# A change to a kernel

A Trainium2 kernel in Tile. Each change is traced through the code before it is run; then its result is given, and at the end why.

## The inputs

From the reference program:

~~~python
D_MODEL = 1024
BATCH = 1
SEQ = 512
DEPTH = 2
N_A = DEPTH // 2
N_B = DEPTH - N_A
POOL_WINDOWS = (2, 4, 8, 16)
N_POOL_GROUPS = len(POOL_WINDOWS)
GROUP_CH = D_MODEL // N_POOL_GROUPS
HEAD_DIM = 64
N_Q_HEADS = D_MODEL // HEAD_DIM
N_KV_HEADS = 4
Q_PER_KV = N_Q_HEADS // N_KV_HEADS
WINDOW = 128
BLOCK = 128
ROPE_THETA = 10000.0
ATTN_SCALE = 1.0 / math.sqrt(HEAD_DIM)
NEG_INF = -1e30
D_FF = 2816
CONV_WIDTH = 3
RMS_EPS = 1e-6
N_MIXERS = 2
N_A_LAYERS = (DEPTH + 1) // 2
N_B_LAYERS = DEPTH // 2
NORM_EPS = 1e-5
D_FF_2 = 4 * D_MODEL
N_MOD = 6
S5_WIDTH = D_MODEL
S5_GROUP = 16
S5_GROUPS = S5_WIDTH // S5_GROUP
S5_STATE = 64
S5_CHUNK = 128
S5_DT_MIN = 0.001
S5_DT_MAX = 0.1
M2_D_INNER = 2 * D_MODEL
M2_HEADDIM = 64
M2_HEADS = M2_D_INNER // M2_HEADDIM
M2_GROUPS = 4
M2_HPG = M2_HEADS // M2_GROUPS
M2_STATE = 128
M2_CONV = 4
M2_CHUNK = 128
M2_CONV_DIM = M2_D_INNER + 2 * M2_GROUPS * M2_STATE
M2_IN_DIM = M2_D_INNER + M2_CONV_DIM + M2_HEADS
M2_DT_MIN = 0.001
def setup_inputs(seed=0):
    out = dict(first_inputs(seed))
    for name, value in second_inputs(seed + 1).items():
        if name != "x":
            out[name + "_2"] = value
    return out
def setup_inputs(seed=0):
    import zlib
    import numpy as np
    out = dict(_drawn_inputs(seed))
    spreads = {}
    factors = {'ffn_conv_b': 3.481,
     'norm_mix_g_2': 5.718,
     'norm_mlp_g_2': 3.869,
     's5_lambda_re_2': 64.0,
     's5_lambda_im_2': 64.0,
     's5_log_dt_2': 64.0,
     's5_b_re_2': 64.0,
     's5_b_im_2': 64.0,
     's5_c_re_2': 64.0,
     's5_c_im_2': 64.0,
     's5_b_glu_2': 8.0,
     'm2_conv_b_2': 43.194,
     'm2_d_2': 52.16,
     'm2_norm_g_2': 25.917}
    for name, (base, spread) in spreads.items():
        noise = np.random.default_rng([zlib.crc32(name.encode()), seed]).standard_normal(out[name].shape)
        drawn = base * np.exp(spread * noise) if base else spread * noise
        out[name] = jnp.asarray(drawn.astype(out[name].dtype))
    for name, factor in factors.items():
        out[name] = (out[name] * factor).astype(out[name].dtype)
    return out
~~~

## The kernel

This version passes the check below. Parts that the changes do not touch are left out, as marked.

~~~python
import math
from contextlib import ExitStack
import numpy as np
import concourse.bass as bass
import concourse.tile as tile
from concourse import mybir
from concourse._compat import with_exitstack
from concourse.masks import make_identity
F32 = mybir.dt.float32
F32R = mybir.dt.float32r
I32 = mybir.dt.int32
AF = mybir.ActivationFunctionType
ALU = mybir.AluOpType
AX = mybir.AxisListType
PSUM = bass.MemoryType.PSUM
DRAM = bass.MemoryType.DRAM
P = 128
S = 512
WC = 1024
D = 1024
KD = D // P
F1 = 2816
JF = F1 // P
F2 = 4096
SSD_P = 600
ATT_P = 400
ALL = ("pool", "ffn0", "attn", "ffn1", "s5", "mlp0", "ssd", "mlp1", "final")
MAGIC = 1.5 * 2.0 ** 23
LN2 = (0.693145751953125, 1.428606765330187e-06)
TWO_PI = (6.28125, 0.0019350051879882812, 3.0199159819567e-07)
ROPE_FREQ = (1.0 / np.power(np.float32(10000.0), np.arange(0, 64, 2, dtype=np.float32) / np.float32(64))).astype(np.float32)
VECS = [
    ("mix_pre_g", 16), ("mix_post_g", 16), ("pool_scale", 8), ("kv_norm_g", 8),
    ("ffn_pre_g", 16), ("ffn_post_g", 16), ("ffn_conv_b", 88), ("ffn_conv_w", 264),
    ("c_2", 8), ("norm_mix_g_2", 16), ("norm_mlp_g_2", 16), ("s5_b_glu_2", 16),
    ("ada_b_2", 96), ("m2_conv_b_2", 24), ("m2_conv_w_2", 96), ("m2_norm_g_2", 16),
]
def f(ap):
    return ap.bitcast(F32)
@with_exitstack
def net_kernel(ctx: ExitStack, tc: tile.TileContext, I: dict, out: bass.AP, parts=ALL):
    nc = tc.nc
    V, A, G, T = nc.vector, nc.scalar, nc.gpsimd, nc.tensor
    cst = ctx.enter_context(tc.tile_pool(name="cst", bufs=1))
    xp = ctx.enter_context(tc.tile_pool(name="xp", bufs=1))
    wp = ctx.enter_context(tc.tile_pool(name="wp", bufs=4))
    hp = ctx.enter_context(tc.tile_pool(name="hp", bufs=2 * KD))
    ap = ctx.enter_context(tc.tile_pool(name="ap", bufs=32))
    tp = ctx.enter_context(tc.tile_pool(name="tp", bufs=14))
    psm = ctx.enter_context(tc.tile_pool(name="psm", bufs=4, space=PSUM))
    psn = ctx.enter_context(tc.tile_pool(name="psn", bufs=1, space=PSUM))
    uid = [0]
    def nm(s):
        uid[0] += 1
        return f"{s}_{uid[0]}"
    def at(s="a", dt=F32):
        return ap.tile([P, S], dt, tag="a", name=nm(s))
    def tt(s="t", dt=F32):
        return tp.tile([P, S], dt, tag="t", name=nm(s))
    def ht(s="h", dt=F32R):
        return hp.tile([P, S], dt, tag="h", name=nm(s))
    def psmm():
        return psm.tile([P, 512], F32, tag="mm", name=nm("mm"))
    FULL = (0, S)
    HALVES = ((0, S // 2), (S // 2, S))
    ident = cst.tile([P, P], F32, name="ident")
    make_identity(nc, ident)
    ones = cst.tile([P, P], F32, name="ones")
    V.memset(ones, 1.0)
    eps1 = cst.tile([P, 1], F32, name="eps1")
    V.memset(eps1, 1e-6)
    eps2 = cst.tile([P, 1], F32, name="eps2")
    V.memset(eps2, 1e-5)
    mod = cst.tile([P, 96], F32, name="mod")
    cond = cst.tile([P, KD], F32, name="cond")
    cond_set = []
    nrow = sum(n for _, n in VECS)
    vec = cst.tile([P, nrow], F32, name="vec")
    voff = {}
    r = 0
    for name, n in VECS:
        voff[name] = r
        r += n
    def load_vecs(tiles=None):
        for t0 in range(0, nrow, P):
            if tiles is not None and t0 // P not in tiles:
                continue
            t1 = min(t0 + P, nrow)
            rt = tt("rt")[:, :P]
            for name, n in VECS:
                o = voff[name]
                a, b = max(o, t0), min(o + n, t1)
                if a < b:
                    flat = I[name]
# ... lines 95 to 103 left out
    def vc(name, i):
        o = voff[name] + i
        return vec[:, o:o + 1]
    def md(i, m, k):
        c = i * 48 + m * 8 + k
        return mod[:, c:c + 1]
    xT = [xp.tile([P, S], F32, name=f"x{k}") for k in range(KD)]
    def load_x():
        with tc.tile_pool(name="xld", bufs=4) as xld:
            src = I["x"].rearrange("b (t p) d -> (b t) p d", p=P)
            xt = []
            for t in range(4):
                a = xld.tile([P, D], F32, tag="xld", name=nm("xld"))
# ... lines 117 to 123 left out
    def wchunk(src, perm=False, gain=None):
        _, a, b = src.shape
        n = a * b
        st = wp.tile([P, WC], F32, tag="ws", bufs=3, name=nm("ws"))
        hi = wp.tile([P, WC], F32R, tag="wh", name=nm("wh"))
        lo = wp.tile([P, WC], F32R, tag="wl", name=nm("wl"))
# ... lines 130 to 143 left out
        return r3(hi), r3(lo)
    def chunks(W, k0, nk, c0, ncol=256, kmax=4, gain=None, **kw):
        for k in range(0, nk, kmax):
            n = min(kmax, nk - k)
            r = (k0 + k) * P
            yield wchunk(W[r:r + n * P, c0:c0 + ncol].rearrange("(k p) n -> p k n", p=P),
                         gain=gain and (gain[0], gain[1] + k), **kw) + (k, n)
    def mm3(ps, wh, wl, xh, xl, first, last):
        T.matmul(ps, wh, xh, start=first, stop=False)
        T.matmul(ps, wh, xl, start=False, stop=False)
        T.matmul(ps, wl, xh, start=False, stop=last)
    def mm_chunk(ps, ch, q, xh, xl, nk, span):
        wh, wl, k0, n = ch
        qs, ts = slice(q * P, (q + 1) * P), slice(*span)
        for k in range(n):
            mm3(ps, wh[:, k, qs], wl[:, k, qs], xh[k0 + k][:, ts], xl[k0 + k][:, ts],
                k0 + k == 0, k0 + k == nk - 1)
    def project(W, k0, nk, c0, tiles, xh, xl, evac, **kw):
        for n in range(tiles[0], tiles[1], 2):
            ps = [psmm(), psmm()]
            for ch in chunks(W, k0, nk, c0 + n * P, **kw):
                for q in range(2):
                    mm_chunk(ps[q], ch, q, xh, xl, nk, FULL)
            for q in range(2):
                evac(n + q, ps[q], FULL)
    class Held:
        def __init__(self, W, k0, nk, c0, tiles):
            self.a, self.tiles, self.ch = (W, k0, nk, c0), tiles, {}
        def run(self, hf, xh, xl, evac, span=None):
            W, k0, nk, c0 = self.a
            for n in range(self.tiles[0], self.tiles[1], 2):
                if n not in self.ch:
                    self.ch[n] = list(chunks(W, k0, nk, c0 + n * P))
                ps = psmm()
                for q in range(2):
                    for ch in self.ch[n]:
                        mm_chunk(ps[:, 256 * q:256 * q + 256], ch, q, xh, xl, nk, HALVES[hf])
                for q in range(2):
                    evac(n + q, ps[:, 256 * q:256 * q + 256], HALVES[hf])
    class Halved:
        def __init__(self, srcs):
            self.srcs = srcs
            self.ps = None
        def load(self):
            self.ch = [list(chunks(*s[:4], **s[4])) for s in self.srcs]
        def run(self, hf, xh, xl):
            if self.ps is None:
                self.ps = [[psmm() for _ in range(s[4].get("ncol", 256) // P)] for s in self.srcs]
            for s, chs, ps in zip(self.srcs, self.ch, self.ps):
                for q, p_ in enumerate(ps):
                    for ch in chs:
                        mm_chunk(p_[:, slice(*HALVES[hf])], ch, q, xh, xl, s[2], HALVES[hf])
    class Norm:
        def __init__(self):
            self.acc = {}
            self.seen = set()
        def add(self, tile_, span, eng):
            a, b = span
            if eng not in self.acc:
                self.acc[eng] = tt("acc")
            dst = self.acc[eng][:, a:b]
            fresh = [(eng, a) not in self.seen, (eng, b) not in self.seen]
            if (eng, a) not in self.seen:
                self.seen.add((eng, a))
                if span == FULL:
                    self.seen.add((eng, HALVES[1][0]))
                A.activation(dst, tile_[:, a:b], AF.Square)
            else:
                sq = tt("sq")
                A.activation(sq[:, a:b], tile_[:, a:b], AF.Square)
                eng.tensor_tensor(dst, dst, sq[:, a:b], ALU.add)
        def rs(self, span, eps, out=None):
            a, b = span
            nb = (b - a) // P
            accs = list(self.acc.values())
            ps = psn.tile([P, 512], F32, tag="n", name=nm("pn"))
            for j in range(nb):
                for i, acc in enumerate(accs):
                    T.matmul(ps[:, j * P:(j + 1) * P], acc[:, a + j * P:a + (j + 1) * P], ones,
                             start=i == 0, stop=i == len(accs) - 1)
            sr = cst.tile([P, 4], F32, tag="nsr", bufs=2, name=nm("sr"))
            A.activation(sr[:, :nb], ps.rearrange("p (j n) -> p j n", n=P)[:, :nb, 0], AF.Sqrt, bias=eps, scale=1.0 / D)
            V.reciprocal(sr[:, :nb], sr[:, :nb])
            dg = tt("dg")
            for j in range(nb):
                V.tensor_scalar(dg[:, j * P:(j + 1) * P], ident, sr[:, j:j + 1], None, ALU.mult)
            if nb == 2:
                p2 = ps[:, 256:]
            else:
                p2 = psn.tile([P, 512], F32, tag="n", name=nm("pn"))
            for j in range(nb):
                T.matmul(p2[:, j * P:(j + 1) * P], ones, dg[:, j * P:(j + 1) * P], start=True, stop=True)
            out = tt("rs") if out is None else out
            A.activation(out[:, a:b], p2[:, :b - a], AF.Copy)
            return out
    def split_to(hi, lo, src, span):
        ts = slice(*span)
        A.activation(hi[:, ts], src, AF.Copy)
        V.tensor_tensor(lo[:, ts], src, f(hi[:, ts]), ALU.subtract)
    def split(src, new):
        hi, lo = new("hi", F32R), new("lo", F32R)
        split_to(hi, lo, src, FULL)
        return hi, lo
    class PreNorm:
        def __init__(self, norm, eps, gain=None, modulate=None):
            self.norm, self.eps, self.gain, self.modulate = norm, eps, gain, modulate
            self.h = None
            if modulate is not None:
                i, m, gname = modulate
                self.gs = cst.tile([P, KD], F32, tag="gs", bufs=2, name=nm("gs"))
                c = i * 48 + (m + 1) * 8
                go = voff[gname] + 8 * i
                V.scalar_tensor_tensor(self.gs, mod[:, c:c + 8], 1.0, vec[:, go:go + 8], ALU.add, ALU.mult)
        def run(self, span):
            if self.h is None:
                self.h = [(ht(), ht()) for _ in range(KD)]
            ts = slice(*span)
            rs = self.norm.rs(span, self.eps)
            for k in range(KD):
                u = tt("u")[:, ts]
                if self.gain is not None:
                    V.scalar_tensor_tensor(u, xT[k][:, ts], vc(self.gain[0], self.gain[1] + k), rs[:, ts],
                                           ALU.mult, ALU.mult)
                else:
                    (G if k % 2 else V).tensor_tensor(u, xT[k][:, ts], rs[:, ts], ALU.mult)
                if self.modulate is not None:
                    i, m, _ = self.modulate
                    V.tensor_scalar(u, u, self.gs[:, k:k + 1], md(i, m, k), ALU.mult, ALU.add)
                split_to(self.h[k][0], self.h[k][1], u, span)
        @property
        def hi(self):
            return [h[0] for h in self.h]
        @property
        def lo(self):
            return [h[1] for h in self.h]
    def engs(k):
        return G if k % 2 else V
    def post_add(ft, sq, gname, g0, span, nxt):
        ts = slice(*span)
        rs = sq.rs(span, eps1)
        for k in range(KD):
            u = tt("u")[:, ts]
            V.scalar_tensor_tensor(u, ft[k][:, ts], vc(gname, g0 + k), rs[:, ts], ALU.mult, ALU.mult)
            engs(k).tensor_tensor(xT[k][:, ts], xT[k][:, ts], u, ALU.add)
            nxt.add(xT[k], span, engs(k))
    def reduce_angle(a, k):
        V.tensor_scalar(k, a, 1.0 / (2 * math.pi), MAGIC, ALU.mult, ALU.add)
        V.tensor_scalar(k, k, MAGIC, None, ALU.subtract)
        for c in TWO_PI:
            V.scalar_tensor_tensor(a, k, -c, a, ALU.mult, ALU.add)
# ... lines 294 to 306 left out
    def ada_units(pool, i):
# ... lines 308 to 312 left out
        for cb in range(12):
            acc = None
            for k in range(KD):
                st = pool.tile([P, 512], F32, tag="as", bufs=2, name=nm("as"))
                nc.sync.dma_start(st, I["ada_w_2"][i][k * P:(k + 1) * P, cb * 512:(cb + 1) * 512])
                if k == 0:
                    acc = pool.tile([P, 512], F32, tag="aa", bufs=1, name=nm("aa"))
# ... lines 320 to 324 left out
            ps = psn.tile([P, 512], F32, tag="n", name=nm("pn"))
# ... lines 326 to 331 left out
    def s5_tables(pool, dr):
        pr, pi = (pool.tile([P, 9, 64], F32, name=nm("s5k")) for _ in range(2))
        cr, ci = (pool.tile([P, 64], F32, name=nm("s5k")) for _ in range(2))
        sg = pool.tile([P, 1], F32, name="s5sg")
# ... lines 336 to 343 left out
        mats = s5_mats(pool, dr, pr, pi, vr, vi, cr, ci, sg, buf[3:])
        next(mats)
        for n in range(8):
            s5_phasors(dr, n, step, sg, buf)
            yield
            for _ in range(3):
                next(mats)
                yield
        yield from mats
    def s5_powers(pool, dr, pr, pi, cr, ci, sg, step):
        def sm(name):
            return pool.tile([P, 64], F32, name=nm(name))
# ... lines 356 to 368 left out
        def scr():
            t, o = tt("scr"), iter((0, 64, 128))
            return lambda d: t[:, (lambda i: slice(i, i + 64))(next(o))].bitcast(d)
        exp_exact(dt, scr())
        G.memset(sg[:64], -1.0)
# ... lines 374 to 407 left out
        def cmul(orr, oi, ar, ai, br, bi, tmp):
            V.tensor_tensor(orr, ar, br, ALU.mult)
            V.tensor_tensor(tmp, ai, bi, ALU.mult)
            V.tensor_tensor(orr, orr, tmp, ALU.subtract)
            V.tensor_tensor(oi, ar, bi, ALU.mult)
            V.tensor_tensor(tmp, ai, br, ALU.mult)
            V.tensor_tensor(oi, oi, tmp, ALU.add)
# ... lines 415 to 452 left out
    def s5_mats(pool, dr, pr, pi, vr, vi, cr, ci, sg, buf):
# ... lines 454 to 457 left out
        dg = pool.tile([16, 64], F32, name="s5dg")
# ... lines 459 to 463 left out
        def load(gb):
            g8 = slice(8 * gb, 8 * gb + 8)
            bs = pool.tile([P, 2, 8, 16], F32, tag="bs", bufs=1, name=nm("bs"))
            for e, (u, v) in enumerate(((bre, bim), (bim, bre))):
                nc.sync.dma_start(bs[:64, e], u[g8].rearrange("g p h -> p g h"))
                nc.sync.dma_start(bs[64:, e], v[g8].rearrange("g p h -> p g h"))
            cs = pool.tile([P, 2, 2, 64], F32, tag="cs", bufs=1, name=nm("cs"))
            for e, (u, v) in enumerate(((cre, cim), (cim, cre))):
                nc.sync.dma_start(cs[:, e, 0], u[g8].rearrange("g h p -> (g h) p"))
                nc.sync.dma_start(cs[:, e, 1], v[g8].rearrange("g h p -> (g h) p"))
            return bs, cs
        nxt = load(0)
        yield
        for gb in range(8):
# ... lines 478 to 482 left out
            cc = pool.tile([P, 2, 8, 16], F32, tag="cc", bufs=1, name=nm("cc"))
# ... lines 484 to 486 left out
            b0 = pool.tile([P, 8, 16], F32, tag="b0", bufs=2, name=nm("b0"))
            b1 = pool.tile([P, 8, 16], F32, tag="b1", bufs=1, name=nm("b1"))
# ... lines 489 to 500 left out
            for hf in range(2):
# ... lines 502 to 504 left out
                cp = pool.tile([P, 4, 9, 16], F32, tag="cp", bufs=2, name=nm("cp"))
# ... lines 506 to 519 left out
    def s5_store(pool, dr, gb, hf, cp, vp, b0, dg):
# ... lines 521 to 535 left out
        dd = pool.tile([16, 4, 16], F32, tag="dd", bufs=1, name=nm("dd"))
# ... lines 537 to 540 left out
    def s5_toeplitz(pool, dr):
        for n in range(8):
            g8 = slice(8 * n, 8 * n + 8)
            tz = pool.tile([P, 8, P], F32, tag="tz", bufs=2, name=nm("tz"))
            for s in range(8):
                j = (8 - s) * 16
                nc.sync.dma_start(tz[16 * s:16 * s + 16], dr["kflat"][g8, :, j:j + P].rearrange("g h j -> h g j"))
            yield
            th = pool.tile([P, 8, P], F32, tag="th", bufs=1, name=nm("th"))
            A.activation(th.rearrange("p g (h t) -> p g t h", h=16), tz.rearrange("p g (t h) -> p g t h", t=8), AF.Copy)
            nc.scalar.dma_start(dr["tab"][n][:, 3072:], th.rearrange("p g j -> p (g j)"))
            yield
    class Layer:
        def __init__(self, pre, load, head, body, tail, chain, lead=1500):
            self.pre, self.load, self.head, self.body, self.tail, self.chain = pre, load, head, body, tail, chain
            self.lead = lead
    def seam(before, after):
        nxt = Norm()
        pre = after.pre(nxt)
        for hf in range(2):
            before.tail(hf, nxt)
            with tc.high_priority(offset=1500):
                before.chain(HALVES[hf], nxt)
                pre.run(HALVES[hf])
        after.load()
        after.head(0, pre)
        after.head(1, pre)
# ... lines 568 to 570 left out
    def pool_layer(fp):
        ft, sq, dh, dl, ch, xt, xr, band = [], Norm(), [], [], [], [], [], []
        ss = fp.tile([P, 8], F32, name="ss")
        rs = fp.tile([P, 4], F32, name="rstm")
        def start():
# ... lines 576 to 582 left out
            for gi in range(4):
                w = 2 << gi
                B = ht("band", F32)[:, :3 * P].rearrange("p (i t) -> p i t", i=3)
# ... lines 586 to 605 left out
        def banded(hf):
            ho = HALVES[hf][0]
            for t in (2 * hf, 2 * hf + 1):
                a = at("xr"), at("xr")
# ... lines 610 to 617 left out
            for k in range(KD):
                B = band[k // 2]
# ... lines 620 to 638 left out
        def tail_(hf, nxt):
            banded(hf)
            a, b = HALVES[hf]
            for n in range(0, KD, 2):
                ps = psmm()
                wh, wl = ch[n // 4]
                for q in range(2):
                    qs = slice(q * P, (q + 1) * P)
                    o = ps[:, 256 * q:256 * q + 256]
                    for k in range(2):
                        kw = n % 4 + k
                        mm3(o, wh[:, kw, qs], wl[:, kw, qs], dh[n + k][:, a:b], dl[n + k][:, a:b], k == 0, k == 1)
                    if hf == 0:
                        ft.append(tt("f") if n + q < 4 else at("f"))
# ... lines 653 to 656 left out
    def ffn_layer(l, phases):
        win, wout = I["ffn_w_in"][l], I["ffn_w_out"][l]
        S_ = {"ah": [], "al": [], "ft": [], "sq": Norm()}
        hd = Halved([(win, 0, KD, 0, {}), (win, 0, KD, F1, {})])
        tl = Held(wout, phases[-1][0], phases[-1][1] - phases[-1][0], 0, (0, 8))
        def conv(t, ps, col):
            wv = lambda i: vc("ffn_conv_w", 3 * 44 * l + 44 * i + col)
            A.activation(t, ps, AF.Identity, bias=vc("ffn_conv_b", 44 * l + col), scale=wv(2))
            V.scalar_tensor_tensor(t[:, 1:], ps[:, :S - 1], wv(1), t[:, 1:], ALU.mult, ALU.add)
            V.scalar_tensor_tensor(t[:, 2:], ps[:, :S - 2], wv(0), t[:, 2:], ALU.mult, ALU.add)
        def glu(j, pg, pv):
            tg, tv = tt("tg"), tt("tv")
            conv(tg, pg, j)
            A.activation(tg, tg, AF.Gelu_apprx_tanh)
            conv(tv, pv, JF + j)
            V.tensor_tensor(tv, tv, tg, ALU.mult)
            hi, lo = split(tv, at)
            S_["ah"].append(hi)
            S_["al"].append(lo)
        def head(hf, pre):
            S_["pre"] = pre
            hd.run(hf, pre.hi, pre.lo)
            if hf:
                for q in range(2):
                    glu(q, hd.ps[0][q], hd.ps[1][q])
        def down(n, ps, span, first, last):
            ts = slice(*span)
            ft = S_["ft"]
            if first:
                ft.append(at("f"))
                A.activation(ft[n], ps, AF.Copy)
            else:
                V.tensor_tensor(ft[n][:, ts], ft[n][:, ts], ps, ALU.add)
                if last:
                    S_["sq"].add(ft[n], span, engs(n))
        def body_():
            hh, hl = S_["pre"].hi, S_["pre"].lo
            bg[0](3)
            for ph, (j0, j1) in enumerate(phases):
                for j in range(j0 if ph else 2, j1, 2):
                    pp = [psmm() for _ in range(4)]
                    cg = chunks(win, 0, KD, j * P)
                    cv = chunks(win, 0, KD, F1 + j * P)
                    for _ in range(2):
                        for i, src in enumerate((cg, cv)):
                            ch = next(src)
                            for q in range(2):
                                mm_chunk(pp[2 * i + q], ch, q, hh, hl, KD, FULL)
                    for q in range(2):
                        glu(j + q, pp[q], pp[2 + q])
                    bg[0](3)
                if ph < len(phases) - 1:
                    def evac(n, ps, span):
                        down(n, ps, span, ph == 0, False)
                        bg[0](1)
                    project(wout, j0, j1 - j0, 0, (0, 8), S_["ah"], S_["al"], evac)
                    S_["ah"], S_["al"] = [], []
        def tail_(hf, nxt):
            tl.run(hf, S_["ah"], S_["al"], lambda n, ps, span: down(n, ps, span, False, True))
        return Layer(lambda nxt: PreNorm(nxt, eps1, gain=("ffn_pre_g", 8 * l)), hd.load, head, body_, tail_,
                     lambda span, nxt: post_add(S_["ft"], S_["sq"], "ffn_post_g", 8 * l, span, nxt))
    def attention_layer(cp, pa):
        S_ = {"ft": [], "sq": Norm()}
        wo = I["w_o"][0]
        C = {}
        ob = {}
        def load():
            fr = cp.tile([1, P], F32, name="fr")
# ... lines 725 to 727 left out
            sgn = cp.tile([P, 1], F32, name="sgn")
            for r in range(4):
                G.memset(sgn[32 * r:32 * r + 32], 1.0 if r % 2 else -1.0)
            pf = pa.tile([P, 4, 256], F32, tag="sc", name="pf")
            T.matmul(pf[:, 0, :P], fr, ones[0:1, :], start=True, stop=True)
            frc = cp.tile([P, 1], F32, name="frc")
# ... lines 734 to 746 left out
            mask = cp.tile([P, 256], F32, name="mask")
# ... lines 748 to 752 left out
            snk = cp.tile([P, 16], F32, name="snk")
# ... lines 754 to 759 left out
        def rope(dst, ps, hf):
            qs, t2 = tt("qs"), tt("t2")
            v = lambda a: a.rearrange("p (j t) -> p j t", j=2)
            cs, sn = (C[i][:, slice(*HALVES[hf])].unsqueeze(1).broadcast_to([P, 2, 256]) for i in ("cos", "sin"))
            for r in range(4):
                o = 32 * (r ^ 1)
                A.activation(qs[32 * r:32 * r + 32], ps[o:o + 32], AF.Copy)
            V.tensor_tensor(v(dst), v(ps), cs, ALU.mult)
            V.tensor_tensor(v(t2), v(qs), sn, ALU.mult)
            V.tensor_tensor(dst, dst, t2, ALU.add)
        def pair_half(W, c0, gain, hf):
            ps = psmm()
            chs = list(chunks(W, 0, KD, c0, gain=gain))
            for q in range(2):
                for ch in chs:
                    mm_chunk(ps[:, 256 * q:256 * q + 256], ch, q, S_["pre"].hi, S_["pre"].lo, KD, HALVES[hf])
                if q == 0:
                    yield ps
        def keys_values(hf):
# ... lines 779 to 782 left out
            for n in range(2):
                for h in range(2):
                    for e in range(2):
                        A.activation(C["kz"][2 * n + h][e][64 * e:64 * e + 64, slice(*HALVES[hf])],
                                     kr[64 * h:64 * h + 64, 256 * n:256 * n + 256], AF.Copy, scale=0.125)
            for ps in pair_half(I["w_kv"], 256, ("kv_norm_g", 0), hf):
# ... lines 789 to 799 left out
        def q_proj(g, th):
            for ps in pair_half(I["w_q"][0], g * 256, ("mix_pre_g", 8), th):
                yield
            C["q", g, th] = tt("qr")
            rope(C["q", g, th], ps, th)
        def o_proj(th):
# ... lines 806 to 808 left out
            for n in range(0, KD, 2):
                ps = psmm()
                chs = list(chunks(wo, 0, KD, n * P))
                for q in range(2):
                    o = ps[:, 256 * q:256 * q + 256]
                    if n + q:
                        yield
                    for ch in chs:
                        mm_chunk(o, ch, q, hi, lo, KD, (0, 256))
                    if th == 0:
                        ft.append(at("f"))
                    A.activation(ft[n + q][:, slice(*HALVES[th])], o, AF.Copy)
                    S_["sq"].add(ft[n + q], HALVES[th], engs(q))
        def head(hf, pre):
            S_["pre"] = pre
            if hf == 0:
                for gen in (keys_values(0), q_proj(0, 0)):
                    for _ in gen:
                        pass
        def body_():
            st = {}
            def scores(g, n):
                k0 = 0 if n else P
                nk = 256 - k0
                sc = pa.tile([P, 4, 256], F32, tag="sc", name=nm("sc"))
                for r in range(4):
                    T.matmul(sc[:, r, k0:], C["q", g, n // 2][:, 256 * (r // 2) + (n % 2) * P:256 * (r // 2) + (n % 2 + 1) * P],
                             C["kz"][g][r % 2][:, n * P - P + k0:n * P + P], start=True, stop=True)
                s = cp.tile([P, 4, 256], F32, tag="s", bufs=4, name=nm("s"))
                V.tensor_tensor(s[:, :, k0:], sc[:, :, k0:],
                                C["mask"][:, k0:].unsqueeze(1).broadcast_to([P, 4, nk]), ALU.add)
                sm = cp.tile([P, 4, 4], F32, tag="st", bufs=4, name=nm("st"))
                m, es, rd, su = (sm[:, i, :] for i in range(4))
                V.tensor_reduce(m, s[:, :, k0:], AX.X, ALU.max)
                sk = C["snk"][:, 4 * g:4 * g + 4]
                V.tensor_tensor(m, m, sk, ALU.max)
                V.tensor_tensor(es, sk, m, ALU.subtract)
                V.tensor_scalar(m, m, -1.0, None, ALU.mult)
                for r in range(4):
                    A.activation(s[:, r, k0:], s[:, r, k0:], AF.Exp, bias=m[:, r:r + 1], accum_out=su[:, r:r + 1])
                A.activation(es, es, AF.Exp)
                V.tensor_tensor(rd, su, es, ALU.add)
                V.reciprocal(rd, rd)
                G.tensor_tensor(s[:, :, k0:], s[:, :, k0:], rd.unsqueeze(2).broadcast_to([P, 4, nk]), ALU.mult)
                st[g, n] = s
            def turn(g, n):
# ... lines 855 to 866 left out
            def values(g, n):
# ... lines 868 to 871 left out
                po = (psn.tile([P, 512], F32, tag="n", name=nm("po")) if n % 2 else
                      pa.tile([P, 512], F32, tag="po", name=nm("po")))
                for i, (hf, pT) in enumerate(pts):
                    T.matmul(po, C["v2"][n - 1 + hf][:, g].rearrange("p e d -> p (e d)"),
                             pT.rearrange("p r q -> p (r q)"), start=i == 0, stop=i == len(pts) - 1)
# ... lines 877 to 886 left out
            def filler():
                for it in list(work_):
                    if it[1] <= done:
                        if next(it[0], order) is order:
                            work_.remove(it)
                        return
# ... lines 893 to 906 left out
        def tail_(hf, nxt):
            if hf:
                for _ in o_proj(1):
                    pass
        return Layer(lambda nxt: PreNorm(nxt, eps1), load, head, body_, tail_,
                     lambda span, nxt: post_add(S_["ft"], S_["sq"], "mix_post_g", 8, span, nxt), lead=4000)
    def mlp_layer(i):
        w1, w2 = I["mlp_w1_2"][i], I["mlp_w2_2"][i]
        S_ = {"ah": [], "al": []}
        hd = Halved([(w1, 0, KD, 0, {}), (w1, 0, KD, 256, {})])
        tl = Held(w2, 3 * KD, KD, 0, (4, 8))
        def up(n, ps, span):
            r = tt("r")
            A.activation(r, ps, AF.Relu)
            G.tensor_tensor(r, r, r, ALU.mult)
            hi, lo = split(r, at)
            S_["ah"].append(hi)
            S_["al"].append(lo)
            bg[0](1)
        def head(hf, pre):
            S_["pre"] = pre
            hd.run(hf, pre.hi, pre.lo)
            if hf:
                for p_ in range(2):
                    for q in range(2):
                        up(2 * p_ + q, hd.ps[p_][q], FULL)
        def down(n, ps, span, nxt=None):
            ts = slice(*span)
            V.scalar_tensor_tensor(xT[n][:, ts], ps, md(i, 5, n), xT[n][:, ts], ALU.mult, ALU.add)
            if nxt is not None:
                nxt.add(xT[n], span, engs(n))
            bg[0](1)
        def body_():
            for q in range(4):
                if q:
                    S_["ah"], S_["al"] = [], []
                project(w1, 0, KD, q * 1024, (0 if q else 4, 8), S_["pre"].hi, S_["pre"].lo, up)
                if q < 3:
                    project(w2, q * KD, KD, 0, (0, 8), S_["ah"], S_["al"], down)
        def tail_(hf, nxt):
            ev = lambda n, ps, span: down(n, ps, span, nxt)
            if hf == 0:
                project(w2, 3 * KD, KD, 0, (0, 4), S_["ah"], S_["al"], ev)
            tl.run(hf, S_["ah"], S_["al"], ev)
        return Layer(lambda nxt: PreNorm(nxt, eps2, modulate=(i, 3, "norm_mlp_g_2")), hd.load, head, body_, tail_,
                     lambda span, nxt: None)
    def s5_layer(dr, pool, pa):
        S_ = {"gh": [None] * KD, "gl": [None] * KD}
# ... lines 955 to 958 left out
        def tabs(n):
            if n < KD:
                vt[n] = [at("vt") for _ in range(2)]
                for i in range(2):
                    nc.gpsimd.dma_start(vt[n][i], dr["tab"][n][:, 1024 + 512 * i:1536 + 512 * i])
                rot[n] = [at("rot") for _ in range(2)]
                for i in range(2):
                    nc.gpsimd.dma_start(rot[n][i], dr["tab"][n][:, 512 * i:512 * i + 512])
        def ctabs(n):
            if n < KD:
                ct[n] = pool.tile([P, 2, 8, P], F32, tag="ct", bufs=2, name=nm("ct"))
                nc.gpsimd.dma_start(ct[n].rearrange("p i g j -> p (i g j)"), dr["tab"][n][:, 2048:])
        def u_out(n, ps):
            usc = tt("usc")
            A.activation(usc.rearrange("p (s c) -> p s c", s=8), ps.rearrange("p (c s) -> p s c", s=8), AF.Copy)
            nc.scalar.dma_start(dr["u"][n].rearrange("s (h g c) -> (h g) s c", h=16, g=8),
                                usc.rearrange("p (s c) -> p s c", s=8))
            U[n] = at("U")
            nc.gpsimd.dma_start(U[n], dr["u"][n].rearrange("s (h j) -> (s h) j", h=16))
        def swapped(src):
            sw = tt("sw")
            A.activation(sw[:64], src[64:], AF.Copy)
            A.activation(sw[64:], src[:64], AF.Copy)
            return sw
        def states(n):
# ... lines 984 to 989 left out
            pv = pa.tile([P, 512], F32, tag="pv", bufs=2, name=nm("pv"))
# ... lines 991 to 1008 left out
        def outputs(n):
            py = pa.tile([P, 512], F32, tag="py", bufs=1, name=nm("py"))
            for g in range(8):
                w = min(P, 512 - g * 64)
                o = py[:, g * 64:g * 64 + w]
                T.matmul(o, ct[n][:, 1, g], U[n][:, g * 64:g * 64 + w], start=True, stop=False)
                T.matmul(o, ct[n][:, 0, g], xs[n][:, g * 64:g * 64 + w], start=False, stop=True)
            ct.pop(n), U.pop(n), xs.pop(n)
            ys = tt("ys")
            A.activation(ys, py, AF.Copy)
            nc.scalar.dma_start(dr["y"][n].rearrange("g (j c) -> j g c", c=64), g3(ys))
        def gelu(n):
            yf = tt("yf")
            nc.gpsimd.dma_start(yf, dr["y"][n].rearrange("g (h j) -> (g h) j", h=16))
            A.activation(yf, yf, AF.Gelu_apprx_tanh)
            nat = yf.rearrange("p (s c) -> p c s", s=8)
            hi, lo = at("gh", F32R), at("gl", F32R)
            c3 = lambda a: a.rearrange("p (c s) -> p c s", s=8)
            A.activation(c3(hi), nat, AF.Copy)
            V.tensor_tensor(c3(lo), nat, f(c3(hi)), ALU.subtract)
            S_["gh"][n], S_["gl"][n] = hi, lo
        def load():
            hd.load()
            tabs(0)
            ctabs(0)
            tabs(1)
        def head(hf, pre):
            S_["pre"] = pre
            hd.run(hf, pre.hi, pre.lo)
            if hf:
                for j in range(4):
                    u_out(j, hd.ps[j // 2][j % 2])
        def glu_mm(pp, chs, ks):
            for i in range(2):
                for ch in chs[i]:
                    wh, wl, k0, n = ch
                    for q in range(2):
                        for k in range(n):
                            if k0 + k in ks:
                                qs = slice(q * P, (q + 1) * P)
                                mm3(pp[2 * i + q], wh[:, k, qs], wl[:, k, qs], S_["gh"][k0 + k], S_["gl"][k0 + k],
                                    k0 + k == 0, k0 + k == KD - 1)
        def glu(n, pv, pg, span, nxt=None):
            ts = slice(*span)
            sgm = tt("sgm")[:, ts]
            A.activation(sgm, pg, AF.Sigmoid, bias=vc("s5_b_glu_2", KD + n))
            V.scalar_tensor_tensor(sgm, pv, vc("s5_b_glu_2", n), sgm, ALU.add, ALU.mult)
            V.scalar_tensor_tensor(xT[n][:, ts], sgm, md(0, 2, n), xT[n][:, ts], ALU.mult, ALU.add)
            if S_["nxt"] is not None:
                S_["nxt"].add(xT[n], span, engs(n))
        def body_():
            hh, hl = S_["pre"].hi, S_["pre"].lo
            ps = {}
            for j in range(2, KD + 4):
                if 4 <= j < KD:
                    if j % 2 == 0:
                        chs = list(chunks(win, 0, KD, j * P, perm=True))
                    ps[j] = psmm()
                    for ch in chs:
                        mm_chunk(ps[j], ch, j % 2, hh, hl, KD, FULL)
                    u_out(j, ps.pop(j))
                if j == KD:
# ... lines 1071 to 1084 left out
        def tail_(hf, nxt):
            S_["nxt"] = nxt
            gh, gl = S_["gh"], S_["gl"]
            if hf == 0:
# ... lines 1089 to 1091 left out
                for n in (2, 4):
                    pp = [psmm() for _ in range(4)]
                    cv, cg = chunks(wg, 0, KD, n * P), chunks(wg, 0, KD, D + n * P)
                    for _ in range(2):
                        for i, src in enumerate((cv, cg)):
                            ch = next(src)
                            for q in range(2):
                                mm_chunk(pp[2 * i + q], ch, q, gh, gl, KD, FULL)
                    for q in range(2):
                        glu(n + q, pp[q], pp[2 + q], FULL)
# ... lines 1102 to 1104 left out
            for i in range(2):
                for q in range(2):
                    for ch in S_["wg"][i]:
                        mm_chunk(pp[i][:, 256 * q:256 * q + 256], ch, q, gh, gl, KD, HALVES[hf])
            for q in range(2):
                glu(6 + q, pp[0][:, 256 * q:256 * q + 256], pp[1][:, 256 * q:256 * q + 256], HALVES[hf])
        return Layer(lambda nxt: PreNorm(nxt, eps2, modulate=(0, 0, "norm_mix_g_2")), load, head, body_, tail_,
                     lambda span, nxt: None)
    def ssd_layer(pool, dpool, pa):
        win, wout = I["m2_w_in_2"][0], I["m2_w_out_2"][0]
        S_ = {"nxt": None}
# ... lines 1116 to 1119 left out
        C = {}
        Y = {}
        h8 = lambda a: a.rearrange("p (r d) -> p r d", r=8)
        def pb():
            return pa.tile([P, 512], F32, tag="b", bufs=3, name=nm("pb"))
        def load():
            tri = pool.tile([P, P], F32, name="tri")
# ... lines 1127 to 1129 left out
            dtb = pool.tile([P, 1], F32, name="dtb")
            alog = pool.tile([P, 1], F32, name="alog")
# ... lines 1132 to 1134 left out
            dv = pool.tile([P, 32], F32, name="dv")
            nc.sync.dma_start(dv, I["m2_d_2"].broadcast_to([P, 32]))
            na = pool.tile([P, 1], F32, name="na")
            exp_exact(alog, lambda d: pool.tile([P, 1], d, tag="sa", bufs=3, name=nm("sa")))
# ... lines 1139 to 1141 left out
        def sm(name):
            return pool.tile([P, P], F32, tag=name, name=nm(name))
        def steps_dt(pd):
# ... lines 1145 to 1151 left out
            it = iter(sc)
            exp_exact(e, lambda d: next(it)[:, :P].bitcast(d))
            z1, z2, q = (t[:, P:2 * P] for t in sc)
            V.tensor_scalar(z1, e, 2.0, None, ALU.add)
# ... lines 1156 to 1168 left out
            acd = dpool.tile([P, P], F32, name="acd")
# ... lines 1170 to 1173 left out
            pt = pb()
            for i, a in enumerate((dt, acs, e)):
                T.transpose(pt[:, i * P:(i + 1) * P], a, ident)
            tmaj = pool.tile([P, 3, P], F32, name="tmaj")
            V.tensor_copy(tmaj, pt[:, :3 * P].rearrange("p (i j) -> p i j", i=3))
            eac = pool.tile([P, P], F32, name="eac")
# ... lines 1180 to 1182 left out
        def conv_silu2(dst, ps, ct):
            t, th = tt("cv"), tt("th")
            wv = lambda i: vc("m2_conv_w_2", 24 * i + ct)
            A.activation(t, ps, AF.Identity, bias=vc("m2_conv_b_2", ct), scale=wv(3))
            for i in (1, 2, 3):
                V.scalar_tensor_tensor(t[:, i:], ps[:, :S - i], wv(3 - i), t[:, i:], ALU.mult, ALU.add)
            A.activation(th, t, AF.Tanh, scale=0.5)
            V.scalar_tensor_tensor(dst, th, 1.0, t, ALU.add, ALU.mult)
        def bc_evac(g, pb_, pc_):
            bf, cf, bt = at("bf"), at("cf"), at("bt")
            conv_silu2(bf, pb_, 16 + g)
            conv_silu2(cf, pc_, 20 + g)
            pt = pb()
            for c in range(4):
                T.transpose(pt[:, c * P:(c + 1) * P], bf[:, c * P:(c + 1) * P], ident)
            A.activation(bt, pt, AF.Copy, scale=0.5)
            Y[g] = dict(bf=bf, cf=cf, bt=bt)
        def proj_bc(g):
            hh, hl = S_["pre"].hi, S_["pre"].lo
            ps = []
            for c0 in (bc0 + g * P, cc0 + g * P):
                ps.append(psmm())
                for ch in chunks(win, 0, KD, c0, **kw8):
                    mm_chunk(ps[-1], ch, 0, hh, hl, KD, FULL)
                yield
            bc_evac(g, *ps)
        def proj_x(g):
            hh, hl = S_["pre"].hi, S_["pre"].lo
            xs = Y[g]["xs"] = [at("xs") for _ in range(4)]
            for n in (0, 2):
                ps = [psmm(), psmm()]
                for ch in chunks(win, 0, KD, 2048 + g * 512 + n * P):
                    for q in range(2):
                        mm_chunk(ps[q], ch, q, hh, hl, KD, FULL)
                    yield
                for q in range(2):
# ... lines 1219 to 1229 left out
        def proj_z(g):
            hh, hl = S_["pre"].hi, S_["pre"].lo
            pz = [psmm() for _ in range(4)]
            for wh, wl, k0, n in chunks(win, 0, KD, g * 512, ncol=512, kmax=2):
                for t in range(4):
                    ts = slice(t * P, (t + 1) * P)
                    for k in range(n):
                        kk = k0 + k
                        T.matmul(pz[t], hh[kk][:, ts], wh[:, k], start=kk == 0, stop=False)
                        T.matmul(pz[t], hh[kk][:, ts], wl[:, k], start=False, stop=False)
# ... lines 1240 to 1248 left out
        def wout_steps(g):
            y = Y[g]
            for n in range(0, 8, 2):
                ps = [psmm(), psmm()]
                for ch in chunks(wout, 4 * g, 4, n * P):
                    for q in range(2):
                        mm_chunk(ps[q], ch, q, y["yh"], y["yl"], 4, FULL)
                for q in range(2):
                    o_evac(n + q, ps[q], FULL)
                yield
        def o_evac(n, ps, span):
            ts = slice(*span)
            V.scalar_tensor_tensor(xT[n][:, ts], ps, md(1, 2, n), xT[n][:, ts], ALU.mult, ALU.add)
            if S_["nxt"] is not None:
                S_["nxt"].add(xT[n], span, engs(n))
        def bcast(a, o, d=64):
            return a[:, o:o + 8].unsqueeze(2).broadcast_to([P, 8, d])
        def st1(i):
# ... lines 1267 to 1271 left out
            ab = pool.tile([P, 8, P], F32, tag="ab", bufs=2, name=nm("ab"))
            nc.gpsimd.dma_start(ab.rearrange("p r l -> p (r l)"),
                                C["acd"][o:o + 8].rearrange("r l -> (r l)").unsqueeze(0).broadcast_to([P, 8 * P]))
            decb = pool.tile([P, 8], F32, tag="decb", bufs=3, name=nm("decb"))
# ... lines 1276 to 1278 left out
            cbm = pool.tile([P, P], F32, tag="cbm", bufs=2, name=nm("cbm"))
# ... lines 1280 to 1324 left out
        def rsqrt(rr, v):
            i = pool.tile([P, 1], I32, tag="ri", bufs=2, name=nm("ri"))
            t = pool.tile([P, 1], F32, tag="rt", bufs=2, name=nm("rt"))
            V.tensor_scalar(i, v.bitcast(I32), 1, None, ALU.logical_shift_right)
            V.tensor_scalar(i, i, -1.0, float(0x5F3759DF), ALU.mult, ALU.add)
            z = i.bitcast(F32)
            for c in (3.0, 12.0, 768.0):
                V.scalar_tensor_tensor(t, z, z, v, ALU.mult, ALU.mult)
                V.scalar_tensor_tensor(rr, t, c, z, ALU.subtract, ALU.mult)
                z = rr
        def st3(i):
# ... lines 1336 to 1339 left out
            if c == 0:
                y["yh"] = [at("yh", F32R) for _ in range(4)]
                y["yl"] = [at("yl", F32R) for _ in range(4)]
                gb = C["gb"] = pool.tile([P, 512], F32, tag="gb", bufs=1, name=nm("gb"))
# ... lines 1344 to 1346 left out
            ss = pool.tile([P, 1], F32, tag="ss", bufs=2, name=nm("ss"))
            rr = pool.tile([P, 1], F32, tag="rr", bufs=2, name=nm("rr"))
# ... lines 1349 to 1359 left out
        def head(hf, pre):
            S_["pre"] = pre
            hd.run(hf, pre.hi, pre.lo)
            if hf:
                steps_dt(hd.ps[0][0])
                bc_evac(0, hd.ps[1][0], hd.ps[2][0])
        def run(gen, n=None):
            while n is None or n > 0:
                if next(gen, gen) is gen:
                    return
                n = None if n is None else n - 1
# ... lines 1371 to 1402 left out
        def tail_(hf, nxt):
            S_["nxt"] = nxt
            y = Y[3]
            tl.run(hf, y["yh"], y["yl"], o_evac)
# ... lines 1407 to 1409 left out
        def __init__(self):
            self.gens = []
        def __call__(self, n):
            for g in list(self.gens):
                for _ in range(n):
                    if next(g, self) is self:
                        self.gens.remove(g)
                        break
        def drain(self):
            while self.gens:
                self(1)
    def finish(last, span, fin, gf):
        dst = out.rearrange("b (t p) d -> (b t) p d", p=P)
        for t in range(span[0] // P, span[1] // P):
            y = fin.tile([P, D], F32, tag="y", bufs=2, name=nm("y"))
            sq = tt("fq")
            ss = fin.tile([P, 4], F32, tag="fs", bufs=2, name=nm("fs"))
# ... lines 1427 to 1438 left out
    dr = {"r8": cst.tile([P, 64], F32, name="r8")}
    dpl = ctx.enter_context(tc.tile_pool(name="dpl", bufs=1, space=DRAM))
    dr["tab"] = dpl.tile([8, P, 4096], F32, name="d_tab")
    dr["u"] = dpl.tile([8, 8, 8192], F32, name="d_u")
    dr["y"] = dpl.tile([8, 8, 8192], F32, name="d_y")
    dr["kflat"] = dpl.tile([64, 16, 256], F32, name="d_k")
    dr["k"] = dr["kflat"].rearrange("g h (z j) -> g h z j", z=2)
    class Source:
        def tail(self, hf, nxt):
            pass
        def chain(self, span, nxt):
            for k in range(KD):
                nxt.add(xT[k], span, engs(k))
# ... lines 1452 to 1459 left out
    def opened(key, **kw):
        stack = ExitStack()
        p_ = stack.enter_context(tc.tile_pool(name=key, bufs=1, reuse_waits="tile", **kw))
        open_pools.append((key, stack))
        return p_
    def close(*keys):
        while open_pools and open_pools[-1][0] in keys:
            open_pools.pop()[1].close()
    def start_ada(i):
        work.gens.append(ada_units(opened("adp"), i))
    def start_tables():
        keep = opened("stk")
        psb = opened("psb", space=PSUM)
        bgps[0] = lambda: psb.tile([P, 512], F32, tag="b", bufs=3, name=nm("pb"))
        work.gens.append(s5_tables(keep, dr))
    def end_tables():
        work.drain()
        close("stk", "psb")
        bgps[0] = psmm
# ... lines 1479 to 1548 left out
    if last:
        gf = fin.tile([P, D], F32, name="gf")
        nc.sync.dma_start(gf, I["final_norm_g_2"].unsqueeze(0).broadcast_to([P, D]))
    nxt = None if names[-1] in ("mlp0", "mlp1", "s5", "ssd") else Norm()
    for hf in range(2):
# ... lines 1554 to 1557 left out
_INS = [
# ... lines 1559 to 1565 left out
def kernel(**inputs):
# ... lines 1567 to 1570 left out
    for name in _INS:
        a = np.ascontiguousarray(inputs[name])
        arrays[f"in_{name}"] = a
        aps[name] = nc.dram_tensor(f"in_{name}", a.shape, mybir.dt.from_np(a.dtype), kind="ExternalInput").ap()
    out = nc.dram_tensor("out_0", (1, S, D), F32, kind="ExternalOutput").ap()
# ... lines 1576 to 1580 left out
~~~

## The check

Each version is built for the chip and then run in the instruction-level simulator with its race detector on. The run must end, and the outputs must be finite and agree with the reference within bounds. A version can fail by a data race, a semaphore race, a deadlock, NaN or inf, wrong values, a read of memory that it has not written, or a refusal by the build. The simulator fills memory that was never written with NaN and refuses most reads of bytes that still belong to an earlier tile. Tile gives a tile its slot at its first write; tiles of one tag take their slots in the order in which the code first writes them, while other ready work may be reordered; a deadlock over slots is found when the kernel is built.

## Change 1, to the kernel above

~~~diff
--- before.py
+++ after.py
@@ -43,10 +43,10 @@
     V, A, G, T = nc.vector, nc.scalar, nc.gpsimd, nc.tensor
     cst = ctx.enter_context(tc.tile_pool(name="cst", bufs=1))
     xp = ctx.enter_context(tc.tile_pool(name="xp", bufs=1))
-    wp = ctx.enter_context(tc.tile_pool(name="wp", bufs=4))
+    wp = ctx.enter_context(tc.tile_pool(name="wp", bufs=3))
     hp = ctx.enter_context(tc.tile_pool(name="hp", bufs=2 * KD))
     ap = ctx.enter_context(tc.tile_pool(name="ap", bufs=32))
-    tp = ctx.enter_context(tc.tile_pool(name="tp", bufs=14))
+    tp = ctx.enter_context(tc.tile_pool(name="tp", bufs=18))
     psm = ctx.enter_context(tc.tile_pool(name="psm", bufs=4, space=PSUM))
     psn = ctx.enter_context(tc.tile_pool(name="psn", bufs=1, space=PSUM))
     uid = [0]
~~~

### Trace

1. The diff has two altered lines in one hunk.
- `wp` goes from `bufs=4` to `bufs=3`. This touches tags "wh" and "wl", each [128, 1024] float32r, 4096 B per partition. Tag "ws" keeps its own `bufs=3`.
- `tp` goes from `bufs=14` to `bufs=18`. This touches tag "t", [128, 512] fp32, 2048 B per partition.
- No instruction, operand, PSUM bank or index changes.

2. Does SBUF grow? Before: `wp` = (3+4+4)×4096 = 45056 B and `tp` = 14×2048 = 28672 B, sum 73728 B. After: (3+3+3)×4096 = 36864 B and 18×2048 = 36864 B, sum 73728 B. The total is unchanged, so space closes.

3. Four more "t" slots only relax slot waits. Every reader of a "t" tile still names the same tile with the same writer, so no new read of unwritten bytes appears.

4. The open question is whether any place needs four "wh"/"wl" tiles live together. `wchunk` allocates one `hi` and one `lo` per chunk. The lines that write them (130 to 143) are left out; `mm3` reads them. A slot is freed only after the last reader of its tile. `chunks` with `kmax=4` and `nk=8` yields two chunks per column block.

5. `project`, `body_` of the FFN, `pair_half` and `o_proj` are checked first. `project` consumes each chunk for q=0,1 before the next, so one is live. The FFN body does `ch = next(src)` and uses it at once. `pair_half` and `o_proj` hold `list(chunks(...))`, which is two chunks. All fit in three slots.

6. `Halved` in `ffn_layer` has `hd = Halved([(win, 0, KD, 0, {}), (win, 0, KD, F1, {})])`. `load` makes four chunks g0, g1, v0, v1. `run(0)` reads g0, g1 for q=0,1 into banks 0 and 1, then v0, v1 into banks 2 and 3. `run(1)` reads g0, g1, v0, v1 again. With three slots, v1's first write waits for g0's release, which follows the half-1 matmuls on g0.
Do those matmuls need v1? They read `pre.hi[:, 256:512]`, which `seam` produces before `after.load()`, and they write `p_[:, 256:512]` of banks 0 and 1, after half-0 matmuls that use only g0 and g1. The dataflow alone has no cycle, provided the scheduler moves half-1 gate matmuls ahead of half-0 value matmuls. Ready work may be reordered, so this place is not proven to deadlock. `mlp_layer` has the same four-chunk head.

7. `Held` in `mlp_layer` is `tl = Held(w2, 3 * KD, KD, 0, (4, 8))`, giving n=4 and n=6 with two chunks each. `run(0)` writes `ps` A (n=4, chunks a0, a1) and B (n=6, chunks b0, b1). `run(1)` reuses `self.ch` with `ps` C and D. b1 needs a0's slot, so it needs C's matmuls. B is first written by its matmul on b0, which has the third slot. In a `seam`, A, B, C then take three of the four "mm" slots in code order. A reordered schedule exists here as well.

8. `Held` in `ffn_layer` is `tl = Held(wout, phases[-1][0], phases[-1][1] - phases[-1][0], 0, (0, 8))`, giving n=0,2,4,6. The last trip count matters: four column blocks, each cached in `self.ch[n]` and read in both halves. The value of `phases` is left out, but each block yields at least one chunk, so at least four "wh" tiles c0, c2, c4, c6 are held; with one chunk per block that matches the old `bufs=4` exactly.

9. The FFN tail is run by hand with three slots and one chunk per block.
- hf=0, n=0: c0 takes slot 0; `ps = psmm()` is tile P0.
- n=2: c2 takes slot 1, tile P1. n=4: c4 takes slot 2, tile P2.
- n=6: c6 has no slot. P3's first write is the matmul on `wh` of c6, so it waits.
- c0 is released only after hf=1, n=0, whose matmuls write P4, a new "mm" tile.
- Tiles of one tag are first written in code order, so P4's first write follows P3's.
The cycle is c6 → release of c0 (or c2, c4) → P4 (or P5, P6) → P3 → c6. No reordering of ready work breaks it, and more chunks per block make it tighter.

10. A second path concerns `seam`: `before.chain(HALVES[0], nxt)` and `pre.run` sit between the two tail calls, and `post_add` for half 0 needs `sq.rs`, which needs `down` for n=6,7. Half-1 `down` allocates "sq" tiles of tag "t" after the half-0 "dg", "rs" and "u" tiles, so these stall behind c6 too. Eighteen slots do not alter that order.

11. The S5 tail reads `S_["wg"][i]` for i=0,1 in both halves; the lines that fill it are left out. The SSD `tl` definition is also left out. Neither is needed for the finding.

12. Space is equal and no access is new, so neither a refusal for space nor a race is expected. The heads in steps 6 and 7 are possible stalls only. The cycle in step 9 holds on every schedule, first at the tail of "ffn0". The forecast is a deadlock over slots, found when the kernel is built.

Verdict before the run: it deadlocks (chance of passing: 4 in 100).

### Result

The version deadlocked.

~~~text
DeadlockException: Deadlock detected!
Tile wh_757_4611 (needed by I-4614, InstActivation from kernel.py::142) is waiting for a slot of tag 'wh' of pool 'wp' (bufs=3); all of that tag's slots are held by wh_739_4496, wh_745_4533, wh_751_4572.
Tile ws_874_5281 (needed by I-5284, InstDMACopy from kernel.py::131) is waiting for a slot of tag 'ws' of pool 'wp' (bufs=3); all of that tag's slots are held by ws_756_4610, ws_864_5190, ws_867_5202.
If the tiles on a line above must be live at the same time, raise bufs= for their tag or give some of them another tag.
  line 1576, in kernel: with tile.TileContext(nc, schedule_with_timeline_sim=True) as tc:
~~~

## Trying a fix

Step 9 found it: "wh_757" is c6, and "wh_739", "wh_745" and "wh_751" are c0, c2 and c4, holding all three "wh" slots under `bufs=3`. The "ws" line follows from "ws_756" awaiting that split. Four "wh"/"wl" slots are needed; "ws" can fund them.

~~~diff
--- before.py
+++ after.py
@@ -44,5 +44,5 @@
     cst = ctx.enter_context(tc.tile_pool(name="cst", bufs=1))
     xp = ctx.enter_context(tc.tile_pool(name="xp", bufs=1))
-    wp = ctx.enter_context(tc.tile_pool(name="wp", bufs=3))
+    wp = ctx.enter_context(tc.tile_pool(name="wp", bufs=4))
     hp = ctx.enter_context(tc.tile_pool(name="hp", bufs=2 * KD))
     ap = ctx.enter_context(tc.tile_pool(name="ap", bufs=32))
@@ -125,5 +125,5 @@
         _, a, b = src.shape
         n = a * b
-        st = wp.tile([P, WC], F32, tag="ws", bufs=3, name=nm("ws"))
+        st = wp.tile([P, WC], F32, tag="ws", bufs=1, name=nm("ws"))
         hi = wp.tile([P, WC], F32R, tag="wh", name=nm("wh"))
         lo = wp.tile([P, WC], F32R, tag="wl", name=nm("wl"))
~~~

Four slots hold c0, c2, c4 and c6, and the four-chunk heads and MLP tail return to their passing count. Space is (1+4+4)×4096 + 18×2048 = 73728 B, unchanged. The new risk is one "ws" slot: each load waits for the previous split, likely its only reader. Chunks are split in code order anyway, so that wait should close no cycle. The left-out lines of `wchunk` are the remaining doubt. Chance of passing: 88 in 100.

The patched version passed the check.

The run confirms that four "wh"/"wl" slots with one "ws" slot pass; it was not made on a chip. The patch cures the fault and keeps `tp` at 18. It gives up the cut of "wh" and "wl" to three slots and takes the same 8192 B from "ws" instead, which costs two load stages: a chunk's load can no longer overlap an earlier split. That c6 is "wh_757" assumes one chunk per block, and that the split alone reads "ws" is a guess at left-out lines. Neither hunk was tested alone.

## Why change 1 failed

The deciding rule is Tile's: tiles of one tag are first written in code order, so the half-1 "mm" tiles, whose matmuls release the cached chunks, follow the half-0 n=6 tile, which needs the fourth chunk. Before the change `bufs=4` on `wp` protected the same `Held` lines, since all four chunks fitted at once.

On a chip. The build stops while the instructions are being ordered, so no program exists and nothing reaches a chip.

The trace in hindsight. Steps 8 and 9 decided it, and they hold.

Step 9 assumed one chunk per block with `phases` left out; the step of 6 in the names of the "wh" holders supports it. Step 12's "ffn0" rested on the left-out layer sequence, and the message names no layer. Step 6's bank numbers were a guess.

Step 6's doubt is likely settled for the FFN head: its four chunks precede the tail's in tag "wh", and the tail's first chunks obtained slots. The MLP head named in step 6, the MLP tail of step 7 and the places in step 11 stay open with three slots: not run. Step 12 calls the place of step 7 a head, but it is a tail. The patched version has four slots, enough for the four chunks counted in steps 6 and 7. Step 2's equal total can also be kept by taking the 8192 B from "ws", as the patched version does.

To carry over. When a pool's `bufs` is lowered, find every place that caches tiles of its tags for a second pass and count them. If the second pass can release a cached tile only after it writes a new tile of some tag, and an earlier tile of that tag cannot be first written until a later cached tile has its slot, then every cached tile up to that one must fit at once.
